# A change to a kernel

A Trainium2 kernel in raw Bass. Each change is traced through the code before it is run; then its result is given, and at the end why.

## The inputs

From the reference program:

~~~python
D_MODEL = 1024
BATCH = 1
SEQ = 256
DEPTH = 2
N_A_LAYERS = DEPTH // 2
N_B_LAYERS = DEPTH - N_A_LAYERS
N_DENSE = (DEPTH + 1) // 2
N_MOE = DEPTH // 2
HEAD_DIM = 64
N_HEADS = D_MODEL // HEAD_DIM
LORA_DECAY = 64
LORA_ICLR = 64
LORA_VRES = 32
LORA_GATE = 160
GN_EPS = 64e-5
LN_EPS = 1e-5
MOBA_BLOCK = 256
MOBA_TOPK = 3
QUERY_CHUNK = 64
D_FF = 2816
N_EXPERTS = 8
TOP_K_EXPERTS = 2
D_FF_EXPERT = 3584
DEEPNORM_ALPHA = (2.0 * DEPTH) ** 0.25
DEEPNORM_BETA = (8.0 * DEPTH) ** -0.25
GRID_W = 64
CTX_LEN = 256
EPS = 1e-6
NEG_INF = -1e30
NA_HEADS = 8
NA_HEAD_DIM = 64
NA_WIN_ROWS = 8
NA_WIN_COLS = 16
NA_WIDTH = NA_HEADS * NA_HEAD_DIM
ML_HEADS = 4
ML_HEAD_DIM = 128
ML_WIDTH = ML_HEADS * ML_HEAD_DIM
ML_CHUNK = 128
ML_CONV = 3
ML_GATES = 4 * ML_HEADS
EVEN_IN = 3 * NA_WIDTH + 4 * ML_WIDTH + ML_GATES
EVEN_OUT = NA_WIDTH + ML_WIDTH
MLA_HEADS = 16
MLA_NOPE = 64
MLA_ROPE = 32
MLA_V = 64
MLA_QK_DIM = MLA_NOPE + MLA_ROPE
MLA_Q_RANK = 256
MLA_KV_RANK = 128
def setup_inputs(seed=0):
    out = dict(first_inputs(seed))
    for name, value in second_inputs(seed + 1).items():
        if name != "x":
            out[name + "_2"] = value
    return out
def setup_inputs(seed=0):
    import zlib
    import numpy as np
    out = dict(_drawn_inputs(seed))
    spreads = {}
    factors = {'rwkv_decay_w1': 8.0,
     'rwkv_decay_w2': 8.0,
     'rwkv_iclr_a0': 5.005,
     'rwkv_iclr_a1': 4.636,
     'rwkv_iclr_a2': 4.84,
     'rwkv_k_k': 4.723,
     'rwkv_k_a': 4.995,
     'rwkv_gn_g': 4.918,
     'rwkv_gn_b': 8.0,
     'ffn_conv_b_2': 4.297,
     'ev_conv_b_2': 8.0,
     'ev_rpb_2': 8.0,
     'od_q_norm_g_2': 8.0,
     'od_kv_norm_g_2': 3.126}
    for name, (base, spread) in spreads.items():
        noise = np.random.default_rng([zlib.crc32(name.encode()), seed]).standard_normal(out[name].shape)
        drawn = base * np.exp(spread * noise) if base else spread * noise
        out[name] = jnp.asarray(drawn.astype(out[name].dtype))
    for name, factor in factors.items():
        out[name] = (out[name] * factor).astype(out[name].dtype)
    return out
~~~

## The kernel

This version passes the check below. Parts that the changes do not touch are left out, as marked.

~~~python
import math
from contextlib import ExitStack
import concourse.bass as bass
from concourse import mybir
F32 = mybir.dt.float32
U32 = mybir.dt.uint32
F32R = mybir.dt.float32r
ALU = mybir.AluOpType
ACT = mybir.ActivationFunctionType
AX = mybir.AxisListType.X
P = 128
D = 1024
KT = D // P
T = 256
TT = T // P
CH = 2048
# ... lines 17 to 24 left out
        self.h, self.n, self.base = handle, 0, 0
    def up(self, by=1):
        self.n += by
        return self.h, by
    def at(self, k):
        return self.h, self.base + k
    def now(self):
        return self.h, self.n
class Kern:
    def __init__(self, nc, ctx, ins, out):
        self.nc, self.ctx, self.i, self.out = nc, ctx, ins, out
# ... lines 36 to 38 left out
        self.landed = [sem(f"weights_landed{s}") for s in range(R)]
# ... lines 40 to 42 left out
        self.load = Sig(sem("small_loads"))
# ... lines 44 to 52 left out
        self.wkv = {n: Sig(sem(f"wkv_{n}")) for n in (
            "w_made", "w_kept", "d_made", "d_kept", "side_made", "side_kept", "eyes", "zeros", "norm_ask",
            "norm_root", "norm_loaded")}
# ... lines 56 to 60 left out
        self.gating = {n: Sig(sem(f"gating_{n}")) for n in (
            "gated", "asked", "given", "summed", "u_made", "u_turned", "peaked", "peaks_back", "args_made", "tapped",
            "active", "rows_kept")}
        self.scan = {n: Sig(sem(f"scan_{n}")) for n in (
            "spread", "broad", "weights", "scored", "keyed", "added", "grown", "weighted", "summed", "scaled", "mixed",
            "read", "turned", "norm_ask", "norm_root", "normed", "flipped", "placed", "gain_in")}
        self.ps = [ctx.enter_context(nc.psum_tensor(f"bank{b}", [P, 512], F32)) for b in range(8)]
        self.plan, self.taken, self.issued, self.later = [], 0, 0, []
        self.ident = sb("ident", [P, P])
        self.ones = sb("ones", [P, P])
        self.junk = sb("junk", [P, 1])
        self.wide = sb("condition_wide", [P, KT, 32])
        self.nphase, self.uniq = 0, 0
    def sig(self, n):
        out = self.free_sigs[:n]
        for s in out:
            s.base = s.n
        return out
    def begin(self):
        self.nphase += 1
        for s in (self.used, self.dve, self.act, self.pool, self.load):
            s.base = s.n
        self.used.base = self.taken
        return self.nc.Block(f"phase{self.nphase}", no_gpsimd_drain=True)
# ... lines 85 to 89 left out
    def stream(self, sp):
        for dst, src in self.later:
            load(self, sp, dst, src)
        self.later = []
        while self.issued < min(self.taken + R, len(self.plan)):
            n = self.issued
            if n >= R:
                sp.wait_ge(self.used.h, n - R + 1)
            sp.dma_start(self.ring[:, n % R, :], self.plan[n]).then_inc(self.landed[n % R], 16)
            self.issued += 1
    def v(self, eng, ins, sig=None):
        s = sig or self.dve
        ins.then_inc(*s.up())
        eng.wait_ge(*s.now())
    def a(self, eng, ins, sig=None):
        s = sig or self.act
        ins.then_inc(*s.up())
        eng.wait_ge(*s.now())
    def g(self, eng, ins, sig=None):
# ... lines 109 to 111 left out
def scratch(K, st, *shapes):
    K.uniq += 1
    return [st.enter_context(K.nc.sbuf_tensor(f"s{K.uniq}_{n}", list(s), F32)) for n, s in enumerate(shapes)]
def load(K, eng, dst, src):
    eng.dma_start(dst, src).then_inc(*K.load.up(16))
def bc(ap, shape):
    return ap.broadcast_to(list(shape))
# ... lines 119 to 122 left out
        def _(pool):
            K.g(pool, nc.gpsimd.memset(K.ident[:, :], 0.0))
            K.g(pool, nc.gpsimd.memset(K.ones[:, :], 1.0))
            K.g(pool, nc.gpsimd.memset(K.wide[:, :, :], 0.0))
            K.g(pool, nc.gpsimd.affine_select(out=K.ident[:, :], in_=K.ident[:, :], compare_op=ALU.not_equal,
                                              fill=1.0, base=0, pattern=[[-1, P]], channel_multiplier=1))
        @block.sync
        def _(sp):
            K.stream(sp)
def load_phase(K, pairs):
    with K.begin() as block:
        @block.scalar
        def _(act):
            for dst, src in pairs:
                load(K, act, dst, src)
            act.wait_ge(*K.load.now())
class Split:
    def __init__(self, K, st, chunks, depth, rows=None):
        self.K, self.first, self.rows = K, K.taken, rows
# ... lines 142 to 144 left out
        self.hi, self.lo = new("w_high", 2 * depth, CH // 2), new("w_low", 2 * depth, CH // 2)
# ... lines 146 to 148 left out
        self.half, self.high, self.low = K.free_sigs[11:14]
# ... lines 150 to 153 left out
    def at(self, c, i):
        return c % self.depth * 2 + i
    def act(self, act, done):
        K = self.K
# ... lines 158 to 171 left out
        K = self.K
# ... lines 173 to 184 left out
def linear_cols(K, jobs, zero=None):
    nc = K.nc
    evac, zeroed = K.sig(2)
# ... lines 188 to 207 left out
            def _(pool):
                K.g(pool, nc.gpsimd.memset(zero, 0.0), zeroed)
        @block.scalar
        def _(act):
            n = 0
            if zero is not None:
                act.wait_ge(*zeroed.at(1))
            for x, chunks, fn in jobs:
                tok = x.shape[2]
                nb = tok // 256
                for c in range(chunks):
                    act.wait_ge(*K.used.at(n + 1))
                    for h in range(2):
                        o = K.ps[n % 3 * 2 + (h if nb == 2 else 0)][:, (0 if nb == 2 else h * tok):][:, 0:tok]
                        last = fn(act, c, h, o)
                    K.a(act, last, evac)
                    n += 1
        @block.sync
        def _(sp):
            K.stream(sp)
def mm_rows(K, pe, x, kts, first=True, final=True, banks=(0, 1, 2, 3), tts=TT):
# ... lines 229 to 239 left out
def linear_rows(K, x, kts, evac, tts=TT, after=None, sqrts=None, root_bufs=(), depth=2, loads=(), tail=None):
# ... lines 241 to 268 left out
            def _(act):
                for dst, src in loads:
                    load(K, act, dst, src)
                if depth:
                    parts.act(act, chunks)
                if sqrts:
                    roots(K, act, *sqrts, root_bufs)
                if tail:
                    tail[1](act)
            @block.vector
            def _(dve):
                if depth:
                    parts.dve(dve, chunks)
                if loads:
                    dve.wait_ge(*K.load.now())
                dve.wait_ge(*K.used.at(chunks))
                if tail:
                    tail[2](dve)
                for tt in range(0 if tail else tts):
                    for h in range(2):
                        K.v(dve, evac(dve, tt, h, K.ps[tt * 2 + h][:, :]))
                if after:
                    after(dve)
            @block.sync
            def _(sp):
                K.stream(sp)
def to_cols(K, rows, cols, tiles, tts=TT, evac=None, width=P, zero=None):
    nc = K.nc
    done, read = K.sig(2)
    jobs = [(tt, j) for tt in range(tts) for j in range(tiles)]
    with K.begin() as block:
        @block.tensor
        def _(pe):
            for n, (tt, j) in enumerate(jobs):
                if n % 4 == 0 and n >= 32:
                    pe.wait_ge(*read.at(n // 4 - 7))
                last = nc.tensor.transpose(K.ps[n // 4 % 8][0:width, n % 4 * P:n % 4 * P + P],
                                           rows(tt, j), K.ident[:, :])
                if n % 4 == 3 or n == len(jobs) - 1:
                    last.then_inc(*done.up())
        @block.scalar
        def _(act):
            for n, (tt, j) in enumerate(jobs):
                if n % 4 == 0:
                    act.wait_ge(*done.at(n // 4 + 1))
                src = K.ps[n // 4 % 8][0:width, n % 4 * P:n % 4 * P + P]
                last = evac(j, tt, src) if evac else nc.scalar.activation(cols(j, tt), src, ACT.Copy)
                if n % 4 == 3 or n == len(jobs) - 1:
                    last.then_inc(*read.up())
            act.wait_ge(*read.now())
        if zero is not None:
            @block.gpsimd
            def _(pool):
                K.g(pool, nc.gpsimd.memset(zero, 0.0))
        @block.sync
        def _(sp):
            K.stream(sp)
def roots(K, act, ask, given, bufs):
    for n, buf in enumerate(bufs):
        act.wait_ge(*ask.at(n + 1))
        K.nc.scalar.activation(buf, buf, ACT.Sqrt).then_inc(*given.up())
def rsqrt(K, dve, ins, buf, sqrts):
    ask, given = sqrts
    K.v(dve, ins, ask)
    dve.wait_ge(*given.at(ask.n - ask.base))
    K.v(dve, K.nc.vector.reciprocal(buf, buf))
def layer_norm(K, dve, z, out, small, g, b, width, groups, eps, sqrts):
    nc = K.nc
    st, mv, rs = small
# ... lines 338 to 350 left out
def gated_hidden(K, st, x, hid, chunks, conv=None):
# ... lines 352 to 448 left out
        def _(sp):
            K.stream(sp)
def rwkv_front(K, units, cols, bones, hsel, bonus, dstate, edge, loads):
    nc, i = K.nc, K.i
    V, A = nc.vector, nc.scalar
    S = K.front
    unit = lambda n, pat="p (j t) -> p j t", **kw: units[:, n, :].rearrange(pat, **kw)
    w0, a0, k_k, k_a, r_k = (cols[:, n, :] for n in range(5))
    xx, vr, gr = unit(0, j=KT), unit(0, j=TT), unit(1, j=TT)
    rT, kT, aT, dec = (unit(n, j=KT) for n in (2, 3, 4, 5))
# ... lines 459 to 461 left out
    AR = units[:, 12:14, :].rearrange("p u (j c a t) -> p (u j) c a t", j=KT // 2, c=TT, a=2)
# ... lines 463 to 467 left out
    def up(ins, name):
        return ins.then_inc(S[name].h, 1)
    def at(name, n):
        return S[name].h, n
# ... lines 472 to 671 left out
            def _(sp):
                fetch(sp, "x_loaded", (xT[:, :, :], i["x_cols"]))
                fetch(sp, "low_loaded", (w1s[:, :, :], i["decay_w1"]), (a1s[:, :, :], i["iclr_a1"]),
                      (g1s[:, :, :], i["gate_g1"]))
                fetch(sp, "low2_loaded", (w2s[:, :], i["decay_w2"]), (a2s[:, :], i["iclr_a2"]),
                      (g2a[:, :], i["gate_g2"][0:P, :]), (g2b[:, :], i["gate_g2"][P:160, :]))
                K.stream(sp)
# ... lines 679 to 682 left out
        S = lambda *s: scratch(K, st, *s)
        units, = S([P, 14, CH])
        unit = lambda n, pat="p (j t) -> p j t", **kw: units[:, n, :].rearrange(pat, **kw)
        cols, = S([P, 5, KT])
# ... lines 687 to 701 left out
        project_residual_norm(K, st, yT, KT, xr, h1, 0, depth=1, loads=[(xr, i["x_rows"])])
def project_residual_norm(K, st, hT, kts, x, out, n, depth=2, loads=()):
# ... lines 704 to 711 left out
        for tt in range(TT):
            z = out[:, tt, :].unsqueeze(1)
            layer_norm(K, dve, z, z, (st_, mv, rs), g[:, :], b[:, :], D, 1, 1e-5, sqrts)
    linear_rows(K, hT, range(kts), evac, after=after, sqrts=sqrts, root_bufs=[rs[:, :]] * TT,
                depth=depth, loads=loads)
def wkv(K, AR, Bt, Kt, vr, G0, G1, G2, G3, Dm, DTs, Wm, tri, level, Brow, Krow, Sbd, dstate, bones, yr, gr, bonus, gg, gb, small):
    nc = K.nc
    V = nc.vector
    S = K.wkv
    XV, SV = AR[:, :, 0, 0, :], AR[:, :, 0, 1, :]
    G = (G0, G1, G2, G3)
    def up(ins, name):
        return ins.then_inc(S[name].h, 1)
# ... lines 725 to 895 left out
        def _(pool):
            for buf in (G2, G1, G3):
                up(nc.gpsimd.memset(buf[:, :, :], 0.0), "zeros")
            pool.wait_ge(S["zeros"].h, 3)
# ... lines 900 to 1032 left out
        def _(sp):
            K.stream(sp)
def attention(K, st, units, outs, room=None):
    nc = K.nc
    V = nc.vector
    N, NG = len(units), len(outs)
    width = lambda u: units[u][1].shape[1]
# ... lines 1040 to 1042 left out
    scored, ready, expd, turned, copied, applied, divided, flipped, landed = K.sig(9)
# ... lines 1044 to 1132 left out
        def _(sp):
            K.stream(sp)
# ... lines 1135 to 1141 left out
def causal_attention(K, h2, h3):
    i = K.i
    with ExitStack() as st:
        hT, kT, oT = scratch(K, st, *[[P, KT, T]] * 3)
        qT, = scratch(K, st, [P, 16, T])
        vr, mask = scratch(K, st, [P, TT, D], [P, P])
        K.uniq += 1
        one, low = (st.enter_context(K.nc.sbuf_tensor(f"s{K.uniq}_{n}", [P, P], F32R)) for n in ("one", "causal"))
# ... lines 1150 to 1159 left out
        units, outs = [], []
        for half in range(2):
# ... lines 1162 to 1188 left out
    V = nc.vector
# ... lines 1190 to 1192 left out
        rt, lg, cmp_, eq, rank, gates, e8, m8, nm, low = scratch(
            K, st, [P, KT, NE], [P, TT, NE], [P, TT, NE, NE], [P, TT, NE, NE], [P, TT, NE], [P, TT, NE],
            [P, TT, NE], [P, TT, NE], [P, TT], [P, NE, NE])
# ... lines 1196 to 1251 left out
            def _(act):
                K.a(act, nc.scalar.activation(K.wide[:, :, 0:2], cT[:, :, :], ACT.Silu))
                act.wait_ge(*req.at(1))
                K.a(act, nc.scalar.activation(e8[:, :, :], e8[:, :, :], ACT.Exp), got)
            @block.sync
            def _(sp):
                K.stream(sp)
# ... lines 1259 to 1262 left out
            def _(pe):
                n = pe.value_load(flag[0:1, 0:1], min_val=0, max_val=T)
                with pe.If(n > CAP):
                    dense[0](pe)
                with pe.Else():
                    routed[0](pe)
            @block.scalar
            def _(act):
                n = act.value_load(flag[0:1, 0:1], min_val=0, max_val=T)
                with act.If(n > CAP):
                    dense[1](act)
                with act.Else():
                    routed[1](act)
            @block.vector
            def _(dve):
                n = dve.value_load(flag[0:1, 0:1], min_val=0, max_val=T)
                with dve.If(n > CAP):
                    dense[2](dve)
                with dve.Else():
                    routed[2](dve)
# ... lines 1283 to 1302 left out
    V = nc.vector
    sg, hrow, hidT = scratch(K, st, [P, TT, 512], [P, TT, 512], [P, 4, T])
    gated, hready, added, tready, turned = K.dense_gated, K.dense_hid, K.dense_added, K.dense_flipped, K.dense_turned
# ... lines 1306 to 1379 left out
def routed_experts(K, h3, acc, gates, slot, iota, st):
    nc = K.nc
    V = nc.vector
# ... lines 1383 to 1389 left out
    S = K.routed
# ... lines 1391 to 1394 left out
    gate, up, flip = K.ps[0][0:CAP, :], K.ps[1][0:CAP, :], K.ps[4][:, 0:4 * CAP]
# ... lines 1396 to 1473 left out
        for half in range(2):
# ... lines 1475 to 1530 left out
    def vector(dve):
# ... lines 1532 to 1558 left out
        def turned(n):
# ... lines 1560 to 1593 left out
        for half in range(2):
# ... lines 1595 to 1598 left out
T2 = 2 * T
EPS = 1e-6
def adaln(K, x4, coef, grow, hT, loads):
    nc, i = K.nc, K.i
    V = nc.vector
    S = K.begun
    for s in S.values():
        s.base = s.n
    tokens, gains, norm_ask, norm_root, normed, squared, summed, rooted, ready, turned, placed = (S[n] for n in (
        "tokens", "gains", "norm_ask", "norm_root", "normed", "squared", "summed", "rooted", "ready", "turned", "placed"))
    with ExitStack() as st:
# ... lines 1610 to 1612 left out
        junk, root, diag = scratch(K, st, [P, D], [P, 4], [P, 4, P])
        hotted, gread, copied, done = K.sig(4)
        with K.begin() as block:
# ... lines 1616 to 1644 left out
            def _(pe):
                def spread(n):
                    l, p = divmod(n, 6)
                    pe.wait_ge(*copied.at(2 * n + 2))
# ... lines 1649 to 1664 left out
                def turn(tt):
                    pe.wait_ge(*ready.at(tt + 1))
                    for q in range(2):
# ... lines 1668 to 1673 left out
                        last.then_inc(*turned.up())
                for b in range(26):
                    if b < 24:
                        if b >= 2:
                            pe.wait_ge(*copied.at(b - 1))
# ... lines 1679 to 1696 left out
            def _(dve):
# ... lines 1698 to 1707 left out
                dve.wait_ge(*squared.at(4))
                K.v(dve, V.tensor_scalar(root[:, :], root[:, :], 1.0 / D, EPS, ALU.mult, ALU.add), summed)
                dve.wait_ge(*rooted.at(1))
# ... lines 1711 to 1714 left out
                for tt in range(4):
                    for q in range(2):
                        dve.wait_ge(*turned.at(2 * tt + q + 1))
# ... lines 1718 to 1720 left out
                dve.wait_ge(*K.load.now())
                row = 0
                for l in range(2):
                    for n in range(2):
                        dve.wait_ge(*done.at(6 * l + 3 * n + 3))
                        for who in range(2 - l):
# ... lines 1727 to 1732 left out
                            K.v(dve, V.tensor_tensor(grow[:, row, :], grow[:, row, :], gng[:, 2 * l + n, :], ALU.mult))
                            row += 1
                    m = K.ps[5 * l][:, 0:64].rearrange("p (q j w) -> p q j w", q=4, w=2)
                    for n in range(2):
                        for who in range(2):
                            K.v(dve, V.tensor_tensor(coef[:, l, n, who, 1, :], m[:, 2 * n, :, who], ab[:, l, 2 * n, :],
                                                     ALU.add))
                            s = coef[:, l, n, who, 0, :]
                            K.v(dve, V.tensor_tensor(s, m[:, 2 * n + 1, :, who], ab[:, l, 2 * n + 1, :], ALU.add))
                            K.v(dve, V.scalar_tensor_tensor(s, s, 1.0, ng[:, l, 2 * n, :], ALU.add, ALU.mult))
                    if l == 0:
                        dve.wait_ge(*placed.at(8))
                        for who in range(2):
                            for j in range(KT):
                                h = hT[:, j, who * T:(who + 1) * T]
                                last = V.tensor_scalar(h, h, coef[:, 0, 0, who, 0, j:j + 1], coef[:, 0, 0, who, 1, j:j + 1],
                                                       ALU.mult, ALU.add)
                        K.v(dve, last)
            @block.sync
            def _(sp):
                sp.dma_start(g[:, :], i["ln_g"][3].partition_broadcast(P)).then_inc(*gains.up(16))
                sp.dma_start(b_[:, :], i["ln_b"][3].partition_broadcast(P)).then_inc(*gains.up(16))
                sp.dma_start(x4[:, TT:2 * TT, :], i["ctx_rows"]).then_inc(*tokens.up(16))
                for dst, src in [(ab[:, :, :, :], i["ada_b_cols"]), (ng[:, :, :, :], i["norm_g_cols"])] + loads:
                    load(K, sp, dst, src)
                for n in range(4):
# ... lines 1759 to 1785 stand in the diff
    S = K.passing
    for s in S.values():
        s.base = s.n
    squared, summed, rooted, renewed, summed2, squared2, rooted2, ready, turned, placed = (S[n] for n in (
        "squared", "summed", "rooted", "renewed", "summed2", "squared2", "rooted2", "ready", "turned", "placed"))
    halves, root, root2, diag = scratch(K, st, [P, 4, 2], [P, 4], [P, 4], [P, 2, P])
    junk, scaled = room
    hT, coef = nxt or (None, None)
    def tensor(pe):
        if not nxt:
            return
        for tt in range(tts):
            pe.wait_ge(*ready.at(tt + 1))
            for b in range(2):
                for m in range(4):
                    j = 4 * b + m
                    last = nc.tensor.matmul(K.ps[2 * tt + b][:, m * P:(m + 1) * P], x[:, tt, j * P:(j + 1) * P],
                                            diag[:, tt % 2, :], start=True, stop=True)
                last.then_inc(*turned.up())
    def scalar(act):
        def square(tt):
            for h in range(2):
                n = 2 * tt + h
                if n >= 2:
                    act.wait_ge(*squared.at(n - 1))
                elif tt == 0 and h == 0:
                    act.wait_ge(*K.used.now())
                nc.scalar.activation(junk[:, h, :], K.ps[n][:, :], ACT.Square, accum_out=halves[:, tt, h:h + 1])\
                    .then_inc(*squared.up())
        def square2(tt):
            act.wait_ge(*renewed.at(tt + 1))
            act.wait_ge(*squared.at(min(2 * tt + 6, 2 * tts)))
            if tt:
                act.wait_ge(*squared2.at(tt))
            nc.scalar.activation(junk[:, 0:2, :].rearrange("p h n -> p (h n)"), x[:, tt, :], ACT.Square,
                                 accum_out=root2[:, tt:tt + 1]).then_inc(*squared2.up())
        def place(tt):
            act.wait_ge(*turned.at(2 * tt + 1))
# ... lines 1824 to 1827 left out
        for tt in range(min(2, tts)):
            square(tt)
        for s in range(tts + (2 if nxt else 0)):
            if s < tts:
                act.wait_ge(*summed.at(s + 1))
                nc.scalar.activation(root[:, s:s + 1], root[:, s:s + 1], ACT.Sqrt).then_inc(*rooted.up())
# ... lines 1834 to 1837 left out
            if nxt:
                if 0 <= s - 1 < tts:
                    act.wait_ge(*summed2.at(s))
                    nc.scalar.activation(root2[:, s - 1:s], root2[:, s - 1:s], ACT.Sqrt).then_inc(*rooted2.up())
# ... lines 1842 to 1845 left out
        if nxt:
            act.wait_ge(*placed.at(tts))
    def vector(dve):
        def total(tt):
            dve.wait_ge(*squared.at(2 * tt + 2))
# ... lines 1851 to 1854 left out
        for s in range(tts + (2 if nxt else 0)):
            if s + 1 < tts:
                total(s + 1)
            if s < tts:
                r = root[:, s:s + 1]
                dve.wait_ge(*rooted.at(s + 1))
# ... lines 1861 to 1872 left out
            if nxt and 0 <= s - 1 < tts:
                if s >= 3:
                    dve.wait_ge(*turned.at(2 * (s - 2)))
# ... lines 1876 to 1878 left out
            if nxt and s >= 2:
                tt = s - 2
                dve.wait_ge(*turned.at(2 * tt + 2))
# ... lines 1882 to 1886 left out
def conv_ffn(K, x, tts, hT, conv, gates, room, nxt=None):
# ... lines 1888 to 1892 left out
def even_layer(K, x4, hT, gates, nxt):
    nc, i = K.nc, K.i
    V = nc.vector
    with ExitStack() as st:
        units, = scratch(K, st, [P, 9, CH])
        inner = st.enter_context(ExitStack())
# ... lines 1899 to 1906 left out
        K.later = [(b5[64 * (qr % 2):64 * (qr % 2) + 64, h, qr // 2, :, :],
                    i["rpb"][h, 7 - qr:11 - qr, :, :].rearrange("r q k -> q r k")) for qr in range(4) for h in range(8)]
# ... lines 1909 to 1915 left out
        keep = lambda dst, f=1.0: lambda act, c, h, o: nc.scalar.activation(dst[:, 2 * c + h, :], o, ACT.Copy, scale=f)
        linear_cols(K, [(hT, 2, keep_apart(K, naq, 64 ** -0.5)), (hT, 2, keep(nak)), (hT, 4, keep(raw))],
                    zero=naq[:, :, :])
        G8, lf, tmp, bb, tot, u8 = scratch(K, inner, [P, 2, 4, 2, 4], *[[P, 2, 4, 4]] * 5)
# ... lines 1920 to 1927 left out
        linear_rows(K, yT, range(KT), None, tts=4, depth=1, tail=lambda s: passage(
            K, s, x4, 4, gates, nxt, (one(2, t=512)[:, 0:2, :], units[:, 3, 0:D])))
def mlstm_gates(K, hT, outs, raw, spare, bias, window, gate, conv, tri, G8, lf, tmp, bb, tot, u8, args, SEQ):
    nc = K.nc
    V = nc.vector
    (gw, gb), (cw, cb) = gate, conv
    S = K.gating
    for s in S.values():
        s.base = s.n
    gated, asked, given, summed, u_made, u_turned, peaked, peaks_back, args_made, tapped, active, kept = (
        S[n] for n in ("gated", "asked", "given", "summed", "u_made", "u_turned", "peaked", "peaks_back", "args_made",
                       "tapped", "active", "rows_kept"))
    taps = [spare[:, n * T2:(n + 1) * T2] for n in range(2)]
    run = [spare[0:16, 2 * T2 + n * 384:2 * T2 + (n + 1) * 384].rearrange("p (d t) -> p d t", d=2) for n in range(2)]
    diag = spare[0:16, 2 * T2 + 768:2 * T2 + 800].rearrange("p (d c) -> p d c", d=2)
# ... lines 1943 to 2055 left out
            def keep(m):
                act.wait_ge(*K.used.at(2 * m + 2))
                for tt in range(4):
                    last = nc.scalar.activation(outs[m][:, tt, :], K.ps[tt][:, :], ACT.Sigmoid if m == 2 else ACT.Copy)
                K.a(act, last, kept)
# ... lines 2061 to 2077 left out
        def _(sp):
            K.stream(sp)
def neighbourhood(K, q, k, v, bias, yT, room):
    units, outs = [], []
    for tt in range(4):
        keys = range(tt // 2 * 2, 4)
# ... lines 2084 to 2089 left out
def mlstm(K, cqk, vrow, gate, hrow, yT, hT, naq, units, u8, args, mask, SEQ):
    nc = K.nc
    V = nc.vector
    S = K.scan
    for s in S.values():
        s.base = s.n
    spread, broad, weights, scored, keyed, added, grown, weighted, summed, scaled, mixed, read, ask, rooted, normed, flipped, placed = (
        S[n] for n in ("spread", "broad", "weights", "scored", "keyed", "added", "grown", "weighted", "summed", "scaled",
                       "mixed", "read", "norm_ask", "norm_root", "normed", "flipped", "placed"))
    gain_in, turned = S["gain_in"], S["turned"]
# ... lines 2100 to 2115 left out
    later, never, decay, write, negmu = (args[:, n] for n in range(5))
    cols = lambda tt: slice(tt * P, (tt + 1) * P)
    head = lambda h: slice(h * P, (h + 1) * P)
    with K.begin() as block:
        @block.tensor
        def _(pe):
# ... lines 2122 to 2140 left out
            def grow(k):
# ... lines 2142 to 2194 left out
        def _(dve):
# ... lines 2196 to 2202 left out
            def state(k):
                for d in range(2):
                    for h in range(4):
                        src = K.ps[3 + 2 * ((k - 1) % 2) + d][:, head(h)]
# ... lines 2207 to 2246 left out
            for k in range(3):
                dve.wait_ge(*turned.at(2 if k < 2 else 4))
# ... lines 2249 to 2273 left out
            dve.wait_ge(*rooted.at(1))
# ... lines 2275 to 2283 left out
        def _(act):
            def rows(i):
                for d in range(2):
                    if i >= 2:
                        act.wait_ge(*broad.at(2 * i + d - 3))
                    for h in range(4):
                        last = nc.scalar.activation(diag[:, i % 2, d, head(h)], K.ident[:, :], ACT.Copy,
                                                    scale=negmu[:, d, step[i][d], h:h + 1])
# ... lines 2292 to 2305 left out
            weight(2)
            weight(3)
            for i in range(4):
                act.wait_ge(*scaled.at(i + 1))
                for h in range(4):
                    last = nc.scalar.activation(hrow[:, order[i], head(h)], K.ps[3][:, head(h)], ACT.Copy,
                                                scale=den[:, 0, h:h + 1])
                last.then_inc(*mixed.up())
            act.wait_ge(*ask.at(1))
            nc.scalar.activation(rs, rs, ACT.Sqrt).then_inc(*rooted.up())
            for i in range(4):
                act.wait_ge(*flipped.at(i + 1))
                nc.scalar.activation(yT[:, 4:8, cols(order[i])], K.ps[i][:, :].rearrange("p (h t) -> p h t", h=4), ACT.Copy)\
                    .then_inc(*placed.up())
            act.wait_ge(*placed.now())
        @block.sync
# ... lines 2322 to 2424 stand in the diff
                units += [(qT[0:QK, h, qt * P:(qt + 1) * P], kT[0:QK, h, :],
# ... lines 2426 to 2447 stand in the diff
    room = (grow[:, 0, :].rearrange("p (h n) -> p h n", h=2), grow[:, 1, :])
# ... lines 2449 to 2457 stand in the diff
        @block.sync
        def _(sp):
            sp.dma_start(K.out.rearrange("o (t p) d -> p (o t) d", p=P), rows[:, 0:TT, :]).then_inc(*K.load.up(16))
            sp.wait_ge(*K.load.now())
def build(nc, i, out):
    with ExitStack() as ctx:
        K = Kern(nc, ctx, i, out)
        plan = K.plan
        chunks = lambda name, *r: plan.extend(i[name][n] for n in range(*(r or (i[name].shape[0],))))
        chunks("w_rkv_cols", 4, 8)
        chunks("w_rkv_cols", 0, 4)
        chunks("w_rkv_rows")
        chunks("rwkv_w_out")
        chunks("ffn_w_in")
        chunks("ffn_w_down")
        chunks("moba_qk")
# ... lines 2474 to 2485 left out
        x4 = ctx.enter_context(nc.sbuf_tensor("x4", [P, 2 * TT, D], F32))
# ... lines 2487 to 2510 left out
def shape_constants(np):
# ... lines 2512 to 2518 left out
    rope = np.stack([np.cos(angle), np.sin(angle)], 1).reshape(TT, P, 2, 2, 8).transpose(1, 0, 2, 3, 4)
# ... lines 2520 to 2603 left out
~~~

## The check

Each version is built for the chip and then run in the instruction-level simulator with its race detector on. The run must end, and the outputs must be finite and agree with the reference within bounds. A version can fail by a data race, a semaphore race, a deadlock, NaN or inf, wrong values, a read of memory that it has not written, or a refusal by the build. The simulator fills memory that was never written with NaN and refuses most reads of bytes that still belong to an earlier tile.

## Change 1, to the kernel above

~~~diff
--- before.py
+++ after.py
@@ -1759,27 +1759,6 @@
                     load(K, sp, grb[:, n, :], i["ada_b_gates"][n].partition_broadcast(P))
                     load(K, sp, gng[:, n, :], i["norm_g_gates"][n].partition_broadcast(P))
                 K.stream(sp)
-def rms_phase(K, st, srcs, finish):
-    nc = K.nc
-    width = srcs[0].shape[1]
-    junk, ss = scratch(K, st, [P, width], [P, len(srcs)])
-    sqd, ask, given = K.sig(3)
-    with K.begin() as block:
-        @block.scalar
-        def _(act):
-            for n, src in enumerate(srcs):
-                K.a(act, nc.scalar.activation(junk[:, :], src, ACT.Square, accum_out=ss[:, n:n + 1]), sqd)
-            roots(K, act, ask, given, [ss[:, n:n + 1] for n in range(len(srcs))])
-        @block.vector
-        def _(dve):
-            for n in range(len(srcs)):
-                dve.wait_ge(*sqd.at(n + 1))
-                r = ss[:, n:n + 1]
-                rsqrt(K, dve, nc.vector.tensor_scalar(r, r, 1.0 / width, EPS, ALU.mult, ALU.add), r, (ask, given))
-                finish(dve, n, r)
-        @block.sync
-        def _(sp):
-            K.stream(sp)
 def passage(K, st, x, tts, gates, nxt, room):
     nc = K.nc
     V = nc.vector
@@ -2322,103 +2301,211 @@
         def _(sp):
             sp.dma_start(mg, K.i["ev_ml_norm_g"].partition_broadcast(P)).then_inc(*gain_in.up(16))
             K.stream(sp)
-def odd_layer(K, x4, hT, gates, nxt, room):
+def latent(K, st, hT, wkv, wq, ups, ckvT, cqT, kT, qT, vr, H, QK):
+    nc, i = K.nc, K.i
+    V = nc.vector
+    S = K.latent
+    for s in S.values():
+        s.base = s.n
+    (first_in, table_in, up_in, kv_made, q_made, squared, ask, rooted, copied, spun, kv_diag, q_diag, kv_turned, kv_kept,
+     rope_turned, q_turned, q_kept, wide, wide_kept, key, key_kept, value, value_kept, turned, flipped, landed, landed_v) = (
+        S[n] for n in (
+            "first_in", "table_in", "up_in", "kv_made", "q_made", "squared", "ask", "rooted", "copied", "spun", "kv_diag",
+            "q_diag", "kv_turned", "kv_kept", "rope_turned", "q_turned", "q_kept", "wide", "wide_kept", "key", "key_kept",
+            "value", "value_kept", "turned", "flipped", "landed", "landed_v"))
+    wuk, wuv, wuq = ups
+    g, ckv, cq, rope, t4, rt = scratch(K, st, [P, 3], [P, 4, 160], [P, TT, T], [P, TT, 2, 2, 8], [P, 4, H * 8],
+                                       [P, 6])
+    diag = kT[:, 13, 0:TT * P].rearrange("p (t n) -> p t n", t=TT)
+    kdiag = kT[:, 12, :].rearrange("p (t n) -> p t n", t=4)
+    qr = hT.rearrange("p k t -> p (k t)")[:, 0:TT * H * QK].rearrange("p (t n) -> p t n", t=TT)
+    kvs = lambda tt: K.ps[(1, 2, 6, 7)[tt]][:, 0:160]
+    qs = lambda tt: K.ps[3 * tt][:, 0:T]
+    key_bank = lambda h: (6, 7, 4)[h % 3]
+    value_bank = lambda n: (3, 0, 1, 2)[n % 4]
+    cols = lambda tt: slice(tt * P, (tt + 1) * P)
+    with K.begin() as block:
+        @block.tensor
+        def _(pe):
+            def keys(h0, h1):
+                for h in range(h0, h1):
+                    if h >= 3:
+                        pe.wait_ge(*key_kept.at(h - 2))
+                    nc.tensor.matmul(K.ps[key_bank(h)][0:64, :], wuk[:, h * 64:(h + 1) * 64], ckvT[:, :],
+                                     start=True, stop=True).then_inc(*key.up())
+            def queries(tt):
+                for b in range(3):
+                    for k in range(2):
+                        last = nc.tensor.matmul(K.ps[b][:, :], cqT[:, k, cols(tt)], wuq[:, k, b * 512:(b + 1) * 512],
+                                                start=(k == 0), stop=(k == 1))
+                    last.then_inc(*wide.up())
+            def values(n):
+                pe.wait_ge(*(wide_kept.at(6) if n < 4 else value_kept.at(n - 3)))
+                tt, b = divmod(n, 2)
+                nc.tensor.matmul(K.ps[value_bank(n)][:, :], ckvT[:, cols(tt)], wuv[:, b * 512:(b + 1) * 512],
+                                 start=True, stop=True).then_inc(*value.up())
+            pe.wait_ge(*K.load.now())
+            for tt in range(4):
+                for k in range(KT):
+                    last = nc.tensor.matmul(kvs(tt), hT[:, k, cols(tt)], wkv[:, k, :], start=(k == 0), stop=(k == KT - 1))
+                last.then_inc(*kv_made.up())
+            pe.wait_ge(*first_in.at(16))
+            for tt in range(TT):
+                for k in range(KT):
+                    last = nc.tensor.matmul(qs(tt), hT[:, k, cols(tt)], wq[:, k, :], start=(k == 0), stop=(k == KT - 1))
+                last.then_inc(*q_made.up())
+            pe.wait_ge(*kv_diag.at(1))
+            for tt in range(4):
+                last = nc.tensor.matmul(K.ps[4][:, cols(tt)], ckv[:, tt, 0:P], kdiag[:, tt, :], start=True, stop=True)
+            last.then_inc(*kv_turned.up())
+            pe.wait_ge(*spun.at(1))
+            for tt in range(4):
+                last = nc.tensor.transpose(K.ps[5][0:32, cols(tt)], ckv[:, tt, P:160], K.ident[:, :])
+            last.then_inc(*rope_turned.up())
+            pe.wait_ge(*up_in.at(48))
+            pe.wait_ge(*kv_kept.at(1))
+            keys(0, 3)
+            pe.wait_ge(*q_diag.at(1))
+            for tt in range(TT):
+                for j in range(2):
+                    last = nc.tensor.matmul(K.ps[3][:, j * T + tt * P:j * T + tt * P + P], cq[:, tt, j * P:(j + 1) * P],
+                                            diag[:, tt, :], start=True, stop=True)
+            last.then_inc(*q_turned.up())
+            keys(3, 5)
+            pe.wait_ge(*q_kept.at(1))
+            pe.wait_ge(*copied.at(6))
+            queries(0)
+            keys(5, 8)
+            pe.wait_ge(*wide_kept.at(3))
+            queries(1)
+            keys(8, 11)
+            for n in range(8):
+                values(n)
+                if n < 5:
+                    keys(11 + n, 12 + n)
+            pe.wait_ge(*value_kept.at(8))
+            pe.wait_ge(*key_kept.at(16))
+            for n in range(8):
+                tt, j0 = n // 4, n % 4 * 4
+                if n % 4 == 0:
+                    pe.wait_ge(*turned.at(tt + 1))
+                if n == 5:
+                    pe.wait_ge(*landed.at(1))
+                for j in range(4):
+                    last = nc.tensor.transpose(K.ps[n][0:QK, cols(j)], qr[:, tt, (j0 + j) * QK:(j0 + j + 1) * QK],
+                                               K.ident[:, :])
+                last.then_inc(*flipped.up())
+        @block.vector
+        def _(dve):
+            def rotate(x, table, n):
+                t = [t4[:, m, 0:8 * n].rearrange("p (n e) -> p n e", n=n) for m in range(4)]
+                for ax in range(2):
+                    lo, hi = x[:, :, 16 * ax:16 * ax + 8], x[:, :, 16 * ax + 8:16 * ax + 16]
+                    cos, sin = table(0, ax), table(1, ax)
+                    for m, (a, b) in enumerate(((lo, cos), (hi, sin), (lo, sin), (hi, cos))):
+                        last = V.tensor_tensor(t[m], a, b, ALU.mult)
+                    K.v(dve, last)
+                    V.tensor_tensor(lo, t[0], t[1], ALU.subtract)
+                    last = V.tensor_tensor(hi, t[2], t[3], ALU.add)
+                    K.v(dve, last)
+            def rooting(a, b, width, n):
+                K.v(dve, V.tensor_scalar(rt[:, a:b], rt[:, a:b], 1.0 / width, EPS, ALU.mult, ALU.add), ask)
+                dve.wait_ge(*rooted.at(n))
+                K.v(dve, V.reciprocal(rt[:, a:b], rt[:, a:b]))
+            for tt in range(4):
+                dve.wait_ge(*kv_made.at(tt + 1))
+                K.v(dve, V.tensor_copy(ckv[:, tt, :], kvs(tt)), copied)
+            dve.wait_ge(*squared.at(4))
+            rooting(0, 4, P, 1)
+            for tt in range(4):
+                last = V.tensor_scalar(kdiag[:, tt, :], K.ident[:, :], rt[:, tt:tt + 1], None, ALU.mult)
+            K.v(dve, last, kv_diag)
+            dve.wait_ge(*table_in.at(32))
+            rotate(ckv[:, 0:TT, P:160], lambda f, ax: rope[:, :, f, ax, :], TT)
+            K.v(dve, V.memset(K.junk[:, :], 0.0), spun)
+            for tt in range(TT):
+                dve.wait_ge(*q_made.at(tt + 1))
+                K.v(dve, V.tensor_copy(cq[:, tt, :], qs(tt)), copied)
+            dve.wait_ge(*squared.at(6))
+            rooting(4, 6, T, 2)
+            for tt in range(TT):
+                last = V.tensor_scalar(diag[:, tt, :], K.ident[:, :], rt[:, 4 + tt:5 + tt], None, ALU.mult)
+            K.v(dve, last, q_diag)
+            for tt in range(TT):
+                for b in range(3):
+                    dve.wait_ge(*wide.at(3 * tt + b + 1))
+                    K.v(dve, V.tensor_copy(qr[:, tt, b * 512:(b + 1) * 512], K.ps[b][:, :]), wide_kept)
+                rotate(qr[:, tt, :].rearrange("p (h e) -> p h e", h=H)[:, :, 64:96],
+                       lambda f, ax: bc(rope[:, tt, f, ax, :].unsqueeze(1), [P, H, 8]), H)
+                K.v(dve, V.memset(K.junk[:, :], 0.0), turned)
+            for n in range(8):
+                dve.wait_ge(*value.at(n + 1))
+                K.v(dve, V.tensor_copy(vr[:, n // 2, n % 2 * 512:n % 2 * 512 + 512], K.ps[value_bank(n)][:, :]), value_kept)
+            for n in range(1, 8, 2):
+                dve.wait_ge(*flipped.at(n + 1))
+                K.v(dve, V.tensor_scalar(qT[0:QK, n % 4 * 4:n % 4 * 4 + 4, cols(n // 4)],
+                                         K.ps[n][0:QK, :].rearrange("p (j t) -> p j t", j=4), QK ** -0.5, None, ALU.mult),
+                    landed_v)
+        @block.scalar
+        def _(act):
+            def keep(h0, h1):
+                for h in range(h0, h1):
+                    act.wait_ge(*key.at(h + 1))
+                    nc.scalar.activation(kT[0:64, h, :], K.ps[key_bank(h)][0:64, :], ACT.Copy).then_inc(*key_kept.up())
+            for tt in range(4):
+                act.wait_ge(*copied.at(tt + 1))
+                nc.scalar.activation(kT[:, 14, cols(tt)], ckv[:, tt, 0:P], ACT.Square, accum_out=rt[:, tt:tt + 1])\
+                    .then_inc(*squared.up())
+            act.wait_ge(*ask.at(1))
+            nc.scalar.activation(rt[:, 0:4], rt[:, 0:4], ACT.Sqrt).then_inc(*rooted.up())
+            for tt in range(TT):
+                act.wait_ge(*copied.at(tt + 5))
+                nc.scalar.activation(kT[:, 15, tt * T:(tt + 1) * T], cq[:, tt, :], ACT.Square, accum_out=rt[:, 4 + tt:5 + tt])\
+                    .then_inc(*squared.up())
+            act.wait_ge(*table_in.at(32))
+            act.wait_ge(*kv_turned.at(1))
+            nc.scalar.activation(ckvT[:, :], K.ps[4][:, :], ACT.Copy, scale=g[:, 2:3]).then_inc(*kv_kept.up())
+            act.wait_ge(*ask.at(2))
+            nc.scalar.activation(rt[:, 4:6], rt[:, 4:6], ACT.Sqrt).then_inc(*rooted.up())
+            keep(0, 3)
+            act.wait_ge(*q_turned.at(1))
+            for j in range(2):
+                last = nc.scalar.activation(cqT[:, j, :], K.ps[3][:, j * T:(j + 1) * T], ACT.Copy, scale=g[:, j:j + 1])
+            last.then_inc(*q_kept.up())
+            keep(3, 16)
+            act.wait_ge(*rope_turned.at(1))
+            for tt in range(4):
+                last = nc.scalar.activation(kT[64:96, :, cols(tt)], bc(K.ps[5][0:32, cols(tt)].unsqueeze(1), [32, H, P]),
+                                            ACT.Copy)
+            last.then_inc(*landed.up())
+            for n in range(0, 8, 2):
+                act.wait_ge(*flipped.at(n + 1))
+                nc.scalar.activation(qT[0:QK, n % 4 * 4:n % 4 * 4 + 4, cols(n // 4)],
+                                     K.ps[n][0:QK, :].rearrange("p (j t) -> p j t", j=4), ACT.Copy, scale=QK ** -0.5)\
+                    .then_inc(*landed.up())
+            act.wait_ge(*landed.now())
+        @block.sync
+        def _(sp):
+            sp.dma_start(wq, i["od_w_dq"]).then_inc(*first_in.up(16))
+            sp.dma_start(g[:, :], i["od_norm_g"]).then_inc(*table_in.up(16))
+            sp.dma_start(rope[:, :, :, :, :], i["rope"]).then_inc(*table_in.up(16))
+            sp.dma_start(wuk, i["od_w_uk"]).then_inc(*up_in.up(16))
+            sp.dma_start(wuq[:, :, :], i["od_w_uq"]).then_inc(*up_in.up(16))
+            sp.dma_start(wuv, i["od_w_uv"]).then_inc(*up_in.up(16))
+            K.stream(sp)
+def odd_layer(K, x4, hT, wkv, gates, nxt, room):
     nc, i = K.nc, K.i
     V = nc.vector
     H, QK = 16, 96
     with ExitStack() as st:
-        kT, qT, vr = scratch(K, st, [P, H, T2], [P, H, T], [P, 4, D])
-        cqT, ckvT, oT, g = scratch(K, st, [P, 2, T], [P, T2], [P, KT, T], [P, 3])
+        oT, = scratch(K, st, [P, KT, T])
+        inner = st.enter_context(ExitStack())
+        kT, qT, vr = scratch(K, inner, [P, H, T2], [P, H, T], [P, 4, D])
+        cqT, ckvT = scratch(K, inner, [P, 2, T], [P, T2])
         with ExitStack() as st1:
-            wkv, wq = scratch(K, st1, [P, KT, 160], [P, KT, T])
-            ckv, cq, rope, t4 = scratch(K, st1, [P, 4, 160], [P, TT, T], [P, TT, 2, 2, 8], [P, 4, 2, 8])
-            load_phase(K, [(wkv[:, :, :], i["od_w_dkv"]), (wq[:, :, :], i["od_w_dq"]), (g[:, :], i["od_norm_g"]),
-                           (rope[:, :, :, :, :], i["rope"])])
-            low, = K.sig(1)
-            with K.begin() as block:
-                @block.tensor
-                def _(pe):
-                    for tt in range(4):
-                        for w, b, n in ((wkv, tt, 160), (wq, 4 + tt, T))[:2 if tt < TT else 1]:
-                            for k in range(KT):
-                                last = nc.tensor.matmul(K.ps[b][:, 0:n], hT[:, k, tt * P:(tt + 1) * P], w[:, k, :],
-                                                        start=(k == 0), stop=(k == KT - 1))
-                    last.then_inc(*low.up())
-                @block.vector
-                def _(dve):
-                    dve.wait_ge(*low.at(1))
-                    for tt in range(4):
-                        K.v(dve, V.tensor_copy(ckv[:, tt, :], K.ps[tt][:, 0:160]))
-                        if tt < TT:
-                            K.v(dve, V.tensor_copy(cq[:, tt, :], K.ps[4 + tt][:, 0:T]))
-                            rotate(K, dve, ckv[:, tt, 128:160].unsqueeze(1), rope[:, tt], t4)
-                @block.sync
-                def _(sp):
-                    K.stream(sp)
-            for t, n, w in ((ckv, 4, P), (cq, TT, T)):
-                with ExitStack() as s2:
-                    rms_phase(K, s2, [t[:, tt, 0:w] for tt in range(n)], lambda dve, m, r, t=t, w=w: K.v(
-                        dve, V.tensor_scalar(t[:, m, 0:w], t[:, m, 0:w], r, None, ALU.mult)))
-            to_cols(K, lambda tt, j: ckv[:, tt, 0:P], None, 1, tts=4, evac=lambda j, tt, src: nc.scalar.activation(
-                ckvT[:, tt * P:(tt + 1) * P], src, ACT.Copy, scale=g[:, 2:3]))
-            to_cols(K, lambda tt, j: cq[:, tt, j * P:(j + 1) * P], None, 2, evac=lambda j, tt, src: nc.scalar.activation(
-                cqT[:, j, tt * P:(tt + 1) * P], src, ACT.Copy, scale=g[:, j:j + 1]))
-            to_cols(K, lambda tt, j: ckv[:, tt, P:160], None, 1, tts=4, width=32,
-                    evac=lambda j, tt, src: nc.scalar.activation(
-                        kT[64:96, :, tt * P:(tt + 1) * P], bc(src.unsqueeze(1), [32, H, P]), ACT.Copy))
-        with ExitStack() as st1:
-            wuk, wuv, wuq = scratch(K, st1, [P, D], [P, D], [P, 2, H * QK])
-            qr = hT.rearrange("p k t -> p (k t)")[:, 0:TT * H * QK].rearrange("p (t n) -> p t n", t=TT)
-            rope, t4 = scratch(K, st1, [P, TT, 2, 2, 8], [P, 4, H * 8])
-            load_phase(K, [(wuk[:, :], i["od_w_uk"]), (wuv[:, :], i["od_w_uv"]), (wuq[:, :, :], i["od_w_uq"]),
-                           (rope[:, :, :, :, :], i["rope"])])
-            kd, kr, vd, qd = K.sig(4)
-            with K.begin() as block:
-                @block.tensor
-                def _(pe):
-                    for h in range(H):
-                        if h >= 2:
-                            pe.wait_ge(*kr.at(h - 1))
-                        nc.tensor.matmul(K.ps[h % 2][0:64, :], wuk[:, h * 64:(h + 1) * 64], ckvT[:, :],
-                                         start=True, stop=True).then_inc(*kd.up())
-                    for tt in range(4):
-                        for b in range(2):
-                            n = 2 * tt + b
-                            if n >= 3:
-                                pe.wait_ge(*vd.at(n - 2))
-                            nc.tensor.matmul(K.ps[2 + n % 3][:, :], ckvT[:, tt * P:(tt + 1) * P],
-                                             wuv[:, b * 512:(b + 1) * 512], start=True, stop=True).then_inc(*qd.up())
-                    for tt in range(TT):
-                        for b in range(3):
-                            n = 3 * tt + b
-                            if n >= 3:
-                                pe.wait_ge(*vd.at(8 + n - 2))
-                            for k in range(2):
-                                last = nc.tensor.matmul(K.ps[5 + b][:, :], cqT[:, k, tt * P:(tt + 1) * P],
-                                                        wuq[:, k, b * 512:(b + 1) * 512], start=(k == 0), stop=(k == 1))
-                            last.then_inc(*qd.up())
-                @block.scalar
-                def _(act):
-                    for h in range(H):
-                        act.wait_ge(*kd.at(h + 1))
-                        nc.scalar.activation(kT[0:64, h, :], K.ps[h % 2][0:64, :], ACT.Copy).then_inc(*kr.up())
-                    act.wait_ge(*kr.now())
-                @block.vector
-                def _(dve):
-                    for n in range(14):
-                        dve.wait_ge(*qd.at(n + 1))
-                        dst, src = ((vr[:, n // 2, n % 2 * 512:n % 2 * 512 + 512], 2 + n % 3) if n < 8 else
-                                    (qr[:, (n - 8) // 3, (n - 8) % 3 * 512:(n - 8) % 3 * 512 + 512], 5 + (n - 8) % 3))
-                        K.v(dve, V.tensor_copy(dst, K.ps[src][:, :]), vd)
-                    for tt in range(TT):
-                        rotate(K, dve, qr[:, tt, :].rearrange("p (h e) -> p h e", h=H)[:, :, 64:96], rope[:, tt],
-                               t4[:, :, :])
-                @block.sync
-                def _(sp):
-                    K.stream(sp)
-            to_cols(K, lambda tt, j: qr[:, tt, j * QK:(j + 1) * QK], None, H, width=QK,
-                    evac=lambda j, tt, src: nc.scalar.activation(qT[0:QK, j, tt * P:(tt + 1) * P], src, ACT.Copy,
-                                                                 scale=QK ** -0.5))
+            wuq, = scratch(K, st1, [P, 2, H * QK])
+            wuk, wuv = (qT[:, 4 * n:4 * n + 4, :].rearrange("p h t -> p (h t)") for n in range(2))
+            latent(K, st1, hT, wkv, oT[:, :, :], (wuk, wuv, wuq), ckvT, cqT, kT, qT, vr, H, QK)
         units, outs = [], []
         for half in range(2):
             for qt in range(TT):
@@ -2426,22 +2513,15 @@
                            [vr[:, b, h * 64:(h + 1) * 64] for b in range(4)], None) for h in range(8 * half, 8 * half + 8)]
                 outs.append(oT[:, 4 * half:4 * half + 4, qt * P:(qt + 1) * P])
         with ExitStack() as st1:
-            attention(K, st1, units, outs)
+            attention(K, st1, units, outs, (hT[:, 0:4, :], hT[:, 4:8, :]))
+        inner.close()
         linear_rows(K, oT, range(KT), None, depth=1, tail=lambda s: passage(K, s, x4, TT, gates, nxt, room))
-def rotate(K, dve, x, table, tmp):
-    V = K.nc.vector
-    n = x.shape[1]
-    for ax in range(2):
-        lo, hi = x[:, :, 16 * ax:16 * ax + 8], x[:, :, 16 * ax + 8:16 * ax + 16]
-        cos, sin = (bc(table[:, f, ax, :].unsqueeze(1), [P, n, 8]) for f in range(2))
-        t = [tmp[:, m].rearrange("p a b -> p (a b)")[:, 0:8 * n] if len(tmp.shape) == 4 else tmp[:, m, 0:8 * n]
-             for m in range(4)]
-        t = [a.rearrange("p (n e) -> p n e", n=n) for a in t]
-        for m, (a, b) in enumerate(((lo, cos), (hi, sin), (lo, sin), (hi, cos))):
-            K.v(dve, V.tensor_tensor(t[m], a, b, ALU.mult))
-        K.v(dve, V.tensor_tensor(lo, t[0], t[1], ALU.subtract))
-        K.v(dve, V.tensor_tensor(hi, t[2], t[3], ALU.add))
 def second_stack(K, x4):
+    over = [*K.scan.values(), *K.gating.values()]
+    K.latent = dict(zip((
+        "first_in", "table_in", "up_in", "kv_made", "q_made", "squared", "ask", "rooted", "copied", "spun", "kv_diag",
+        "q_diag", "kv_turned", "kv_kept", "rope_turned", "q_turned", "q_kept", "wide", "wide_kept", "key", "key_kept",
+        "value", "value_kept", "turned", "flipped", "landed", "landed_v"), over))
     coef, grow, hT = scratch(K, K.ctx, [P, 2, 2, 2, 2, KT], [P, 6, D], [P, KT, T2])
     cw, cb = scratch(K, K.ctx, [P, 2, 2 * FC // P, 3], [P, 2, 2 * FC // P])
     half = hT[:, :, :].rearrange("p k t -> p (k t)")[:, 0:KT * T].rearrange("p (k t) -> p k t", k=KT)
@@ -2449,9 +2529,11 @@
     adaln(K, x4, coef, grow, hT, [(cw[:, l], K.i["ffn_conv_w"][l]) for l in range(2)]
           + [(cb[:, l], K.i["ffn_conv_b"][l]) for l in range(2)])
     even_layer(K, x4, hT[:, :, :], [grow[:, 0, :], grow[:, 1, :]], (hT, coef[:, 0, 1]))
+    wkv, = scratch(K, K.ctx, [P, KT, 160])
+    K.later = [(wkv[:, :, :], K.i["od_w_dkv"])]
     conv_ffn(K, x4, 4, hT[:, :, :], (cw[:, 0], cb[:, 0]), [grow[:, 2, :], grow[:, 3, :]], room,
              (hT, coef[:, 1, 0]))
-    odd_layer(K, x4, hT[:, :, :], [grow[:, 4, :]], (half, coef[:, 1, 1]), room)
+    odd_layer(K, x4, hT[:, :, :], wkv[:, :, :], [grow[:, 4, :]], (half, coef[:, 1, 1]), room)
     conv_ffn(K, x4, TT, half, (cw[:, 1], cb[:, 1]), [grow[:, 5, :]], room)
 def store_rows(K, rows):
     with K.begin() as block:
~~~

### Trace

1. Hunks in order.
- Hunk 1 removes `rms_phase`.
- Hunk 2 adds `latent`, one block for PE, DVE, ACT and SP. It uses banks 0 to 7, 27 semaphores and scratch `g, ckv, cq, rope, t4, rt`. `diag` is `kT[:,13]`, `kdiag` is `kT[:,12]`, the Square outputs go to `kT[:,14]` and `kT[:,15]`, `qr` aliases `hT`, `wuk`/`wuv` alias `qT[:,0:8]`, and `wq` aliases `oT`.
- Hunk 3 passes `hT` halves as `room` to `attention`, adds `inner.close()` and removes `rotate`.
- `second_stack` builds `K.latent` from the `scan` and `gating` Sigs. `wkv` is loaded through `K.later`.

2. Semaphores. `scan` has 19 names and `gating` 12, so 31 cover 27. `s.base = s.n` rebases each. `up_in` takes three DMAs and PE waits `up_in.at(48)`. `table_in` takes two, and both DVE and ACT wait 32. `first_in` takes one and PE waits 16. Every DMA wait is on the full count. `first_in`, `table_in` and `up_in` reuse `spread`, `broad` and `weights`, which are non-zero by then. The Trainium skill (DMA: Bandwidth & Descriptors) wants a DMA semaphore at 0 at first use and waits on multiples of 16. This is an open risk whose size depends on counts left out.

3. `wkv` is loaded by the first `K.stream` of `conv_ffn` and counted in `K.load.n`. PE begins with `pe.wait_ge(*K.load.now())`, which covers it.

4. Banks, first half. `kvs` uses 1, 2, 6, 7 and `qs` uses 0 and 3.
- DVE copies each after `kv_made`/`q_made`. ACT squares the SBUF copies after `copied.at(tt+1)` and `copied.at(tt+5)`.
- `squared.at(4)` and `.at(6)` match 4 + 2 increments. `rooting` raises `ask` to 1 and 2 and waits `rooted` 1 and 2.
- Bank 4: the `kdiag` matmuls wait `kv_diag`, ACT reads after `kv_turned`, and PE's `keys(0,3)` follows `kv_kept.at(1)`. Keys 0, 1, 2 go to banks 6, 7, 4, and `kv_diag` follows `copied` 4 on DVE, so 6 and 7 are free.
- Bank 3: the q-turn waits `q_diag`, which follows `copied` 6.
- `queries(0)` on banks 0 to 2 waits `q_kept` and `copied.at(6)`.

5. Can the `ckv` accesses collide? The DVE rotate changes columns 128:160 while PE reads `ckv[:, tt, 0:P]`, so the bytes are disjoint. The transposes wait `spun`. In `rotate`, four products end in `K.v`, then `lo` and `hi` are written and a second `K.v` follows. The next axis rewrites `t` only after that wait. The rope view `rope[:, :, f, ax, :]` is [P,2,8], matching `lo`.

6. `qr` over `hT`. `hT` holds 8·512 = 4096 elements, and `qr` takes 2·1536 = 3072. The last PE read of `hT` is the `qs` matmuls. DVE writes `qr` after `wide.at(1)`, raised by a later matmul. The Trainium skill (TensorE: Matmul & The Clock Gate) states that matmuls finish in program order, so this is ordered.

7. Keys ring. Key h waits `key_kept.at(h-2)`, which means the copy of h−3, the last user of that bank. For h=3 that is at(1) on bank 6, and for h=15 it is at(13), the copy of h=12 on bank 6. PE issues 0–2, 3–4, 5–7, 8–10, then 11–15 inside the value loop, 16 in all.
- Values go to banks 3, 0, 1, 2, 3, 0, 1, 2. For n<4 the wait is `wide_kept.at(6)`, and bank 3 was freed by `q_kept`. For n=4 the wait is `value_kept.at(1)`, and for n=7 it is at(4).
- Deadlock check: ACT `keep(0,3)` needs keys issued before PE's `q_diag` wait. `keys(3,5)` needs `key_kept` 1 and 2, which exist before ACT's `q_turned` wait. DVE raises `turned` before it waits on `value`. No cycle appears.

8. Do the `kT` aliases lose to the key copies? `kdiag` (head 12) is written by DVE and read by PE before `kv_turned`. ACT's `keep(12)` comes after `act.wait_ge(*kv_turned.at(1))`. `diag` (head 13) is closed the same way by `q_turned`. The rope copy into `kT[64:96, :, ...]` comes later still on ACT.
- Heads 14 and 15 are ACT writes followed by ACT writes. ACT waits `ask.at(2)`, which DVE raises after `squared.at(6)`, so all six Squares are complete before any `keep`.

9. The rope copy against `keep(3,16)` on ACT: partitions 64:96 against 0:64, disjoint. It waits `rope_turned`. Input starts at partition 0 and output at 64, as in the removed `to_cols` evac. Both are quadrant starts.

10. Final transposes on banks 0 to 7.
- `value_kept.at(8)` frees 0–3 and `key_kept.at(16)` frees 4, 6, 7.
- Bank 5 is read by the rope copy, and n=5 waits `landed.at(1)`, raised on the last of the four copies. ACT's queue is strict FIFO.
- ACT takes the even banks and DVE the odd ones, so no bank is shared.
- Heads: n=0 gives 0:4 of tile 0, n=3 gives 12:16, n=4 gives 0:4 of tile 1, n=7 gives 12:16 of tile 1. All of `qT[0:96]` is covered.
- `landed` ends at 5, and ACT waits for it.

11. `qT` over `wuk`/`wuv`. `qT[:,0:4]` is 1024 floats, matching D. The first `qT` write waits `flipped.at(1)`, and PE raised that after `value_kept.at(8)` and `key_kept.at(16)`, so every read of both weights is done. `wq` in `oT` has shape [P,8,256], as before, and is consumed before `attention` writes `oT`.

12. Values. The `kdiag` matmul gives out[f,t] = ckv[t,f]·r[t], which is the transpose with the RMS scale, then `g[:,2:3]`. The width is 128 for kv and 256 for q, as in the removed calls. Four `start=True` matmuls share bank 4 on disjoint columns. The Trainium skill (PSUM — Partial Sum Buffer) says `first_mm` clears bits and not data, and nothing accumulates here. The `accum_out` columns of `rt` are each written once before DVE reads them. `K.junk` memsets each end in their own wait.

13. Allocation. `oT` and `g, ckv…` enter the stacks in nested order: `wuq` and the scratch close with `st1`, then `inner` closes. Peak space is near the old one, since `wuk`/`wuv` no longer take room and `wkv` adds 5 KiB for the rest of the run. That 5 KiB also sits under both `conv_ffn` calls, whose totals are left out. How `attention` shapes and uses `room` is left out as well. `qr` is dead by then, and `hT` is next written in `passage`.

14. Weighing. No traced buffer, bank or wait shows a fault. The riskiest new accesses are the bank-5 transpose, closed by `pe.wait_ge(*landed.at(1))`, and the `qT` writes over the weights, closed by `key_kept.at(16)` and `value_kept.at(8)`. What remains open is the reuse of compute semaphores for DMA, the extra 5 KiB, and the unseen `room` handling. The forecast is that it passes.

Verdict before the run: it passes the check (chance of passing: 66 in 100).

### Result

The version passed the check. It also gave the right result on a Trainium2 chip.

## Why change 1 passed

A near version failed with a data race:

~~~text
PsumBankConflict: PSUM bank conflict (core 0): Activation READ(bank1) and the earlier DVE READ(bank1) both use PSUM bank 1, partitions 0-31, and nothing orders them: the earlier instruction is DVE instruction #1865 and engine Activation is only synchronized with DVE instructions through #1864.
Prior Instruction I-21497 : DVE TensorCopy wait:S[scan_scored]>=5 out=[dt.float32@s59_1_set:[[640, 128], [1, 160]]] in=[dt.float32@bank1_set:[[512, 128], [1, 160]]]  update:S[scan_summed]++1
[cut]
~~~

From that version to this one:

~~~diff
--- before.py
+++ after.py
@@ -2454,12 +2454,12 @@
                     nc.scalar.activation(kT[0:64, h, :], K.ps[key_bank(h)][0:64, :], ACT.Copy).then_inc(*key_kept.up())
             for tt in range(4):
-                act.wait_ge(*kv_made.at(tt + 1))
-                nc.scalar.activation(kT[:, 14, cols(tt)], kvs(tt)[:, 0:P], ACT.Square, accum_out=rt[:, tt:tt + 1])\
+                act.wait_ge(*copied.at(tt + 1))
+                nc.scalar.activation(kT[:, 14, cols(tt)], ckv[:, tt, 0:P], ACT.Square, accum_out=rt[:, tt:tt + 1])\
                     .then_inc(*squared.up())
             act.wait_ge(*ask.at(1))
             nc.scalar.activation(rt[:, 0:4], rt[:, 0:4], ACT.Sqrt).then_inc(*rooted.up())
             for tt in range(TT):
-                act.wait_ge(*q_made.at(tt + 1))
-                nc.scalar.activation(kT[:, 15, tt * T:(tt + 1) * T], qs(tt), ACT.Square, accum_out=rt[:, 4 + tt:5 + tt])\
+                act.wait_ge(*copied.at(tt + 5))
+                nc.scalar.activation(kT[:, 15, tt * T:(tt + 1) * T], cq[:, tt, :], ACT.Square, accum_out=rt[:, 4 + tt:5 + tt])\
                     .then_inc(*squared.up())
             act.wait_ge(*table_in.at(32))
~~~

The easiest place to break was the six Squares on ScalarE, which need the same matmul results that VectorE copies out of PSUM. In the near version ScalarE read `kvs(tt)[:, 0:P]` after `kv_made.at(tt + 1)`, the same wait that releases `V.tensor_copy(ckv[:, tt, :], kvs(tt))`. For tt = 0 both read bank 1 with nothing between them. The message names that pair: an Activation read of bank1 and DVE TensorCopy I-21497, 160 columns from bank1, waiting on `scan_scored` (fourth in the zip, `kv_made`) and raising `scan_summed` (ninth, `copied`).

The rule comes from the Trainium skill (PSUM — Partial Sum Buffer): two engines on one bank and quadrant at once collide, read against read included, and colliding reads can return wrong data. The message agrees. The near version on a chip: not run.

This version makes ScalarE wait `copied.at(tt + 1)` and square the SBUF copy `ckv[:, tt, 0:P]`, so VectorE alone reads banks 1, 2, 6 and 7 at that stage. The same edit moves the query Squares from `qs(tt)` (banks 0 and 3) to `cq[:, tt, :]` after `copied.at(tt + 5)`, values 5 and 6 after the four kv copies. That second pair had the same shape; its conflict is not run.

The trace in hindsight. The forecast was right. Step 4 held the deciding fact, "ACT squares the SBUF copies after `copied.at(tt+1)` and `copied.at(tt+5)`", without stating the read-against-read bank rule; step 10 applied that rule to the even and odd banks. The clause of step 13 that `hT` is next written in `passage` is unsupported: `attention` is handed both halves of `hT` as `room`, and the lines that use it are left out.

Steps 2, 3 and 13 rested partly on left-out lines: the earlier counts of `spread`, `broad` and `weights`, the stream calls in `conv_ffn`, the space totals and the use of `room` in `attention`. The build settles the 5 KiB of `wkv`. The simulator pass and the right result on the chip leave no sign of harm from the `room` handling or the reused DMA semaphores in those runs.

To carry over. When phases are merged so that VectorE and ScalarE both consume one matmul result, check that they do not read the same PSUM bank after the same semaphore, since two reads also collide. Here the second engine reads the SBUF copy after waiting on the copy's own semaphore.
